# A change to a kernel

A Trainium2 kernel in raw Bass. Each change is traced through the code before it is run; then its result is given, and at the end why.

## The inputs

From the reference program:

~~~python
D_MODEL = 1024
BATCH = 1
SEQ = 256
DEPTH = 2
N_MIXERS = 4
ALPHA = (2 * DEPTH) ** 0.25
BETA = (8 * DEPTH) ** -0.25
LN_EPS = 1e-5
D_FF = 2816
FFN_HALF = 0.5
RET_HEADS = 4
RET_DK = D_MODEL // RET_HEADS
RET_DV = 2 * RET_DK
RET_CHUNK = 128
ROPE_BASE = 10000.0
RET_GN_EPS = 1e-5
S5_WIDTH = D_MODEL
S5_GROUP = 16
S5_GROUPS = S5_WIDTH // S5_GROUP
S5_STATE = 64
S5_CHUNK = 128
S5_DT_MIN = 1e-3
S5_DT_MAX = 1e-1
RW_HEAD = 64
RW_HEADS = D_MODEL // RW_HEAD
RW_DECAY_LORA = 64
RW_AAA_LORA = 64
RW_GATE_LORA = 128
RW_GN_EPS = 64e-5
RW_N_MIX = 6
LRU_WIDTH = D_MODEL
LRU_BLOCKS = 4
LRU_BLOCK = LRU_WIDTH // LRU_BLOCKS
CONV_WIDTH = 4
LRU_C = 8.0
LRU_A_MIN = 0.9
LRU_A_MAX = 0.999
kernel_name = 'hybrid_ret_s5_rwkv7_rglru_trunk'
~~~

The reference program's inputs, by name, type and shape:

~~~text
x: float32 [1, 256, 1024]
ln_g: float32 [2, 3, 1024]
ln_b: float32 [2, 3, 1024]
ffn_w1: float32 [2, 2, 1024, 2816]
ffn_w3: float32 [2, 2, 1024, 2816]
ffn_w2: float32 [2, 2, 2816, 1024]
ret_w_in: float32 [1, 1024, 6144]
ret_w_out: float32 [1, 2048, 1024]
s5_w_in: float32 [1, 1024, 1024]
s5_a_re: float32 [1, 64, 64]
s5_a_im: float32 [1, 64, 64]
s5_b_re: float32 [1, 64, 64, 16]
s5_b_im: float32 [1, 64, 64, 16]
s5_c_re: float32 [1, 64, 16, 64]
s5_c_im: float32 [1, 64, 16, 64]
s5_d: float32 [1, 1024]
s5_log_step: float32 [1, 64]
s5_w_glu: float32 [1, 1024, 1024]
s5_w_out: float32 [1, 1024, 1024]
rw_mu: float32 [0, 6, 1024]
rw_w_r: float32 [0, 1024, 1024]
rw_w_k: float32 [0, 1024, 1024]
rw_w_v: float32 [0, 1024, 1024]
rw_w0: float32 [0, 1024]
rw_w1: float32 [0, 1024, 64]
rw_w2: float32 [0, 64, 1024]
rw_a0: float32 [0, 1024]
rw_a1: float32 [0, 1024, 64]
rw_a2: float32 [0, 64, 1024]
rw_g1: float32 [0, 1024, 128]
rw_g2: float32 [0, 128, 1024]
rw_k_k: float32 [0, 1024]
rw_k_a: float32 [0, 1024]
rw_r_k: float32 [0, 16, 64]
rw_lnx_g: float32 [0, 1024]
rw_lnx_b: float32 [0, 1024]
rw_w_o: float32 [0, 1024, 1024]
lru_w_in: float32 [0, 1024, 2048]
lru_conv_w: float32 [0, 4, 1024]
lru_conv_b: float32 [0, 1024]
lru_w_a: float32 [0, 4, 256, 256]
lru_b_a: float32 [0, 1024]
lru_w_x: float32 [0, 4, 256, 256]
lru_b_x: float32 [0, 1024]
lru_lambda: float32 [0, 1024]
lru_w_out: float32 [0, 1024, 1024]
~~~

## The kernel

This version passes the check below. Parts that the changes do not touch are left out, as marked.

~~~python
from contextlib import ExitStack
import concourse.bass as bass
from concourse import mybir
ALU = mybir.AluOpType
ACT = mybir.ActivationFunctionType
F32 = mybir.dt.float32
F32R = mybir.dt.float32r
P = 128
D = 1024
T = 256
NT = T // P
KD = D // P
DFF = 2816
KF = DFF // P
BLK = 256
NB_FFN = DFF // BLK
HEADS, DK, DV = 4, 256, 512
NB_RET = (2 * HEADS * DK + 2 * HEADS * DV) // 512
ALPHA = 4.0 ** 0.25
LN_EPS = 1e-5
GN_EPS = 1e-5
CH = 2048
RING = 4
PAIRS = 32
NC = T // 2
NPOW = 7
TURN = 6.283185307179586
TURN_PARTS = (6.28125, 1015 / 2 ** 19, -6.516827184555041e-07)
PI_DOWN = 3.1415925
ROUNDER = 12582912.0
CHUNK_FFN = [0, 65, 98, 143]
CHUNK_RET_IN, CHUNK_RET_OUT = 33, 57
CHUNK_S5_IN, CHUNK_GLU, CHUNK_S5_OUT = 131, 135, 139
N_CHUNKS = 176
U_FFN = [0, 24, 35, 48]
U_RET, U_LAST_HEAD, U_S5_IN = 11, 23, 46
_r = _z = 0
def _take(n, split):
    global _r, _z
    at = (_r, _z)
    _r += n
    if split:
        _z += n
    return at
TR_X, TR_FFN = {}, {}
TR_X[0] = _take(4, True)
TR_FFN[0] = _take(NB_FFN, True)
TR_BT = _take(9, False)
TR_X[1] = _take(4, True)
TR_QK = _take(8, False)
TR_HEAD = _take(8, True)
# ... lines 52 to 56 left out
TR_U = _take(2, False)
TR_X[5] = _take(4, True)
TR_FFN[3] = _take(NB_FFN, True)
def n_out_used(n):
    count = 0
    for first, last in ((22, 32), (57, 64), (87, 97), (120, 130), (139, 142), (165, 175)):
        count += max(0, min(n, last - 1) - first + 1)
    return count
def n_u_done(u):
    return u + 1 - (u > U_LAST_HEAD)
def n_sil(u):
    f = max(f for f in range(4) if U_FFN[f] <= u)
    return NB_FFN * f + u - U_FFN[f] + 1
def build(nc, ins, out):
    ctx = ExitStack()
    with ctx:
        def sb(name, shape, dt=F32):
            return ctx.enter_context(nc.sbuf_tensor(name, shape, dt))
        def sem(name):
            return ctx.enter_context(nc.semaphore(name))
# ... lines 77 to 95 left out
        def carve(at, *dims):
            n = 1
            for d in dims:
                n *= d
            v = region[:, at:at + n]
            if len(dims) == 1:
                return v
            if len(dims) == 2:
                v = v.rearrange("p (a b) -> p a b", a=dims[0])
            if len(dims) == 3:
                v = v.rearrange("p (a b c) -> p a b c", a=dims[0], b=dims[1])
            return v
# ... lines 108 to 137 left out
        U = [ctx.enter_context(nc.psum_tensor(f"U{i}", [P, 512], F32)) for i in range(2)]
        TR = [ctx.enter_context(nc.psum_tensor(f"TR{i}", [P, 512], F32)) for i in range(2)]
        A = ctx.enter_context(nc.psum_tensor("A", [P, 2048], F32))
        bank = [A[:, 512 * i:512 * i + 512] for i in range(4)]
        acc = [A[:, 1024 * t:1024 * t + 1024] for t in range(2)]
        bt_dram = nc.dram_tensor("bt_dram", (KD, P, 4 * P), F32).ap()
        ca_dram = nc.dram_tensor("ca_dram", (P, 2, KD, 4 * 16), F32).ap()
        tab_dram = nc.dram_tensor("tab_dram", (KD, P, 2 * 4 * NC), F32).ap()
# ... lines 146 to 179 left out
        y_in, act_gelu, act_hi, act_split = sem("y_in"), sem("act_gelu"), sem("act_hi"), sem("act_split")
        glu_used, glu_done, sig_done = sem("glu_used"), sem("glu_done"), sem("sig_done")
        z_done, z_hi, z_split = sem("z_done"), sem("z_hi"), sem("z_split")
        def gt_part(gt, b, i):
            v = gt[:, 2 * b:2 * b + 2, :] if isinstance(i, int) else gt[:, bass.ds(4 * i + 2 * b, 2), :]
            return v.rearrange("p a n -> p (a n)")
        def by_parity(src, k):
            return src.rearrange("p (k c a) -> p k a c", k=k, a=2)
        def from_parity(gt, k):
            return gt[:, k:k + 2, :].rearrange("p k (c a) -> p k a c", a=2)
# ... lines 190 to 192 left out
            def load(n, i=0, step=0):
                slot = n % RING
                if n >= RING:
                    sp.wait_ge(w_lo, n - RING + 1 + step * i)
                src = ins["wstream"][n] if step == 0 else \
                    ins["wstream"][bass.ds(n + step * i, 1), :, :].rearrange("a p n -> (a p) n")
                sp.dma_start(raw[:, slot, :], src).then_inc(raw_in[slot], 16)
            def loads(first, last):
                turns = (last - first) // RING
                with sp.Fori(0, turns) as i:
                    for k in range(RING):
                        load(first + k, i, RING)
                for n in range(first + turns * RING, last):
                    load(n)
# ... lines 207 to 227 left out
            def load_bt(kt):
                b = kt % 2
                if kt >= 2:
                    sp.wait_ge(bu_done, kt - 1)
                sp.dma_start(bt[:, b].rearrange("p a n -> p (a n)"), bt_dram[kt]).then_inc(bt_in[b], 16)
            def load_tab(kt):
                b = kt % 2
                if kt >= 2:
                    sp.wait_ge(g_im, kt - 1)
                    for m in (3, 2):
                        sp.wait_ge(prod_done[m], kt - 1)
                sp.dma_start(tab[:, b].rearrange("p a n -> p (a n)"), tab_dram[kt]).then_inc(tab_in[b], 16)
            def load_ct(kt):
                b = kt % 2
                if kt >= 2:
                    sp.wait_ge(y_done, kt - 1)
                sp.dma_start(ct[:, b, 0:2, :], ins["s5_c"][kt]).then_inc(ct_in[b], 16)
                for g in range(2):
                    half = slice(64 * g, 64 * g + 64)
                    for ri in range(2):
                        sp.dma_start(ct[half, b, 2 + ri, :].rearrange("p (i g n) -> p i g n", i=4, g=2)[:, :, g, :],
                                     ca_dram[half, ri, kt, :].rearrange("p (i n) -> p i n", i=4))\
                          .then_inc(ct_in[b], 16)
# ... lines 251 to 275 left out
        def _(pe):
            def w_row(n, k, cols):
                at = n % RING
                return [w[:, at, k * cols[1] + cols[0]:k * cols[1] + cols[0] + 512]
                        for w in (w_hi_sb, w_lo_sb)]
            def product(o, a_hi, a_lo, b_hi, b_lo, start, stop, **group):
                pe.matmul(o, a_hi, b_hi, start=start, stop=False, **group)
                pe.matmul(o, a_hi, b_lo, start=False, stop=False, **group)
                return pe.matmul(o, a_lo, b_hi, start=False, stop=stop, **group)
# ... lines 285 to 337 left out
            def begin_tr(r, i=0, dr=0):
                if r >= 2:
                    pe.wait_ge(t_free[r % 2], r // 2 + dr * i)
# ... lines 341 to 353 left out
            def split_x(l, t, h):
                r = TR_X[l][0] + 2 * t + h
                pe.wait_ge(t_free[r % 2], r // 2 + 1)
            def transpose_g(f, b, i=0):
                r = TR_FFN[f][0] + b
                begin_tr(r, i, 1)
                for t in range(NT):
                    pe.wait_ge(u_free[t], U_FFN[f] + b + 1 + 2 * i)
                for j in range(2):
                    for t in range(NT):
                        last = pe.transpose(TR[r % 2][:, 256 * j + P * t:256 * j + P * t + P],
                                            sil[:, t, P * j:P * j + P], ident[:, :])
                last.then_inc(t_done, 1)
# ... lines 367 to 373 left out
                def gt_ready(b):
                    r = TR_FFN[f][0] + b
                    pe.wait_ge(t_free[r % 2], r // 2 + 1)
# ... lines 377 to 411 left out
            def warm_up(n):
                for _ in range(n):
                    pe.matmul(U[1][:, 0:BLK], sil[:, 0, 0:P], sil[:, 0, :], start=True, stop=True)
# ... lines 415 to 417 left out
            def transpose_qk(b, t):
                r = TR_QK[0] + 2 * b + t
                begin_tr(r)
                pe.wait_ge(rot_done, 2 * b + t + 1)
                for m in range(4):
                    last = pe.transpose(TR[r % 2][:, P * m:P * m + P], rot[t][:, m // 2, m % 2, :], ident[:, :])
                last.then_inc(t_done, 1)
            def scores(h):
                if h == 0:
                    for r in (TR_QK[0] + 6, TR_QK[0] + 7):
                        pe.wait_ge(t_free[r % 2], r // 2 + 1)
                else:
                    pe.wait_ge(sc_masked, h)
                for j, cols in ((0, slice(0, 256)), (1, slice(128, 256))):
                    o = bank[0][:, 0:256] if j == 0 else bank[0][:, 256:384]
                    for d in range(2):
                        last = pe.matmul(o, kt_[:, 2 * h + d, P * j:P * j + P], qt[:, 2 * h + d, cols],
                                         start=d == 0, stop=d == 1)
                last.then_inc(sc_done, 1)
            def o_bank(h, t):
                return U[t][:, :] if h == HEADS - 1 else bank[1 + t]
            def attend(h):
                pe.wait_ge(sc_masked, h + 1)
                for t in range(NT):
                    pe.wait_ge(u_free[t], U_RET + 4 + 2 * h + 1)
                if h == HEADS - 1:
                    for t in range(NT):
                        pe.wait_ge(u_free[t], U_LAST_HEAD)
                elif h >= 1:
                    pe.wait_ge(o_read, 2 * h)
                pe.matmul(o_bank(h, 0), s_sb[:, 0, :], v_sb[:, 0, :], start=True, stop=True).then_inc(o_done, 1)
                pe.matmul(o_bank(h, 1), s_sb[:, 1, :], v_sb[:, 0, :], start=True, stop=False)
                pe.matmul(o_bank(h, 1), s_sb[:, 2, :], v_sb[:, 1, :], start=False, stop=True).then_inc(o_done, 1)
            def transpose_head(h):
                for t in range(NT):
                    r = TR_HEAD[0] + 2 * h + t
                    begin_tr(r)
                    pe.wait_ge(og_done, 2 * h + t + 1)
                    for m in range(4):
                        last = pe.transpose(TR[r % 2][:, P * m:P * m + P], og[:, t, P * m:P * m + P], ident[:, :])
                    last.then_inc(t_done, 1)
            for b in range(NB_RET):
                def between_tiles():
                    if 1 <= b <= 4:
                        transpose_qk(b - 1, 1)
                    if b == 5:
                        scores(0)
                    if b >= 6 and b % 2 == 0:
                        attend(b // 2 - 3)
                    if b >= 7 and b % 2 == 1:
                        scores((b - 5) // 2)
                        transpose_head((b - 7) // 2)
# ... lines 470 to 504 left out
            def transpose_u(t):
                r = TR_U[0] + t
                begin_tr(r)
                pe.wait_ge(u_free[t], U_S5_IN + 1)
                for k in range(4):
                    last = pe.transpose(TR[r % 2][:, P * k:P * k + P], gs[:, t, P * k:P * k + P], ident[:, :])
                last.then_inc(t_done, 1)
            def b_u(kt):
                pe.wait_ge(bt_in[kt % 2], 16 * (kt // 2 + 1))
                pe.wait_ge(upad_ready, kt + 1)
                if kt >= 2:
                    pe.wait_ge(bu_read, kt - 1)
                for ri in range(2):
                    for a in range(2):
                        last = pe.matmul(bank[2 * (kt % 2) + ri], bt[:, kt % 2, 2 * a + ri, :],
                                         upad[:, a].rearrange("p q n -> p (q n)"), start=a == 0, stop=a == 1)
                last.then_inc(bu_done, 1)
# ... lines 522 to 545 left out
            def glu(b, kds):
                for kd in kds:
                    n = CHUNK_GLU + 2 * (kd // 4) + b
                    if kd % 4 == 0:
                        pe.wait_ge(w_lo, n + 1)
# ... lines 551 to 562 left out
                    if kd == 3:
                        last.then_inc(glu_used, 1)
            b_u(2)
            for kt in range(KD):
# ... lines 567 to 580 left out
        def _(act):
            def prep(n, i=0, step=0, used=True):
                if n >= N_CHUNKS:
                    return
                slot = n % RING
                act.wait_ge(raw_in[slot], 16 * (n // RING + 1) + 4 * step * i)
                if not used:
                    act.wait_ge(out_used, n_out_used(n - RING))
                act.activation(w_hi_sb[:, slot, :], raw[:, slot, :], ACT.Copy).then_inc(w_hi, 1)
            def split_x(l, t):
                for h in range(2):
                    r = TR_X[l][0] + 2 * t + h
                    act.wait_ge(t_done, r + 1)
                    act.activation(xt_hi[:, 4 * h:4 * h + 4, P * t:P * t + P],
                                   TR[r % 2][:, :].rearrange("p (k n) -> p k n", k=4), ACT.Copy)\
                       .then_inc(t_hi, 1)
            def scale_x(l, t):
                act.activation(x[:, t, :], x[:, t, :], ACT.Copy, scale=ALPHA).then_inc(x_scaled, 1)
            def load_gb(norm):
                if norm > 0:
                    act.wait_ge(x_ready, 4 * norm)
                for j, name in enumerate(("ln_g", "ln_b")):
                    act.dma_start(gb[:, j, :], ins[name][norm:norm + 1, :].to_broadcast([P, D]))\
                       .then_inc(gb_in, 16)
            def open_stage(l, n, norm):
                if l == 0:
                    s5_exp_dt()
                    s5_trig()
                split_x(l, 0)
                if l == 0:
                    for m in range(2):
                        act.wait_ge(start_in[m], 16)
                        act.activation(w_hi_sb[:, m, 0:CH // 2], raw[:, m, 0:CH // 2], ACT.Copy).then_inc(start_hi, 1)
                        act.wait_ge(raw_in[m], 16)
                        act.activation(w_hi_sb[:, m, CH // 2:CH], raw[:, m, CH // 2:CH], ACT.Copy).then_inc(w_hi, 1)
                scale_x(l, 0)
                if l > 0:
                    prep(n + 2, used=False)
                if l == 1:
                    ret_constants()
                split_x(l, 1)
                scale_x(l, 1)
                if l == 0:
                    prep(n + 2)
                prep(n + 3)
                if norm is not None:
                    load_gb(norm)
            def silu_half(u, t, i=0):
                act.wait_ge(u_done[t], n_u_done(u) + 2 * i)
                act.activation(sil[:, t, :], U[t][:, 0:BLK], ACT.Silu).then_inc(sil_done[t], 1)
            def split_g(f, b, i=0):
                r = TR_FFN[f][0] + b
                act.wait_ge(t_done, r + 1 + 2 * i)
                act.activation(gt_part(gt_hi, b, i), TR[r % 2][:, :], ACT.Copy).then_inc(t_hi, 1)
            def ffn(f, l, norm, late=None):
                n, u = CHUNK_FFN[f], U_FFN[f]
                open_stage(l, n, norm)
                silu_half(u, 0)
                with act.Fori(0, (NB_FFN - 1) // 2) as i:
                    for b in (1, 2):
                        silu_half(u + b - 1, 1, i)
                        prep(n + 2 * b + 2, i, 4)
                        prep(n + 2 * b + 3, i, 4)
                        split_g(f, b - 1, i)
                        silu_half(u + b, 0, i)
                n += 2 * NB_FFN
                silu_half(u + NB_FFN - 1, 1)
                prep(n + 2)
                prep(n + 3)
                split_g(f, NB_FFN - 1)
                prep(n + 4, used=False)
                for p in range(4):
                    prep(n + 5 + 2 * p, used=False)
                    prep(n + 6 + 2 * p, used=False)
                    if late:
                        late(p)
            def s5_exp_dt():
                act.wait_ge(small_in, 16)
                act.activation(small[:, 3, :], small[:, 2, :], ACT.Exp).then_inc(p_dt, 1)
            def s5_trig():
                act.wait_ge(p_theta, 1)
                act.activation(small[:, 11, :], small[:, 4, :], ACT.Exp)
                act.activation(small[:, 12, :], small[:, 10, :], ACT.Sin)
                act.activation(small[:, 13, :], small[:, 10, :], ACT.Sin, scale=0.5).then_inc(p_trig, 1)
            def store_bt(p):
                for kt in (2 * p, 2 * p + 1):
                    r, b = TR_BT[0] + kt, kt % 2
                    act.wait_ge(t_done, r + 1)
                    if kt >= 2:
                        act.wait_ge(bt_out_free[b], 16 * (kt // 2))
                    act.activation(bt_out[:, b, :], TR[r % 2][:, :], ACT.Copy).then_inc(t_free[r % 2], 1)
                    act.wait_ge(t_free[r % 2], r // 2 + 1)
                    act.dma_start(bt_dram[kt], bt_out[:, b, :]).then_inc(bt_out_free[b], 16)
                if p < 3:
                    return
                r = TR_BT[0] + KD
                act.wait_ge(t_done, r + 1)
                act.activation(s5_t.rearrange("p k n -> p (k n)"), TR[r % 2][:, 0:16 * KD], ACT.Copy)\
                   .then_inc(t_free[r % 2], 1)
                act.wait_ge(p_ca, 2)
                act.dma_start(ca_dram.rearrange("p a k n -> p (a k n)"),
                              ca.rearrange("p a b n -> p (a b n)")).then_inc(ca_stored, 16)
            def ret_constants():
                for b in range(2):
                    act.wait_ge(bt_out_free[b], 16 * 4)
                act.wait_ge(ca_stored, 16)
                act.wait_ge(t_free[(TR_BT[0] + KD) % 2], (TR_BT[0] + KD) // 2 + 1)
                act.dma_start(cossin.rearrange("p a t n -> p (a t n)"), ins["cossin"]).then_inc(ret_const_in, 16)
                act.dma_start(masks.rearrange("p h a n -> p (h a n)"), ins["masks"]).then_inc(ret_const_in, 16)
            ffn(0, 0, 0, late=store_bt)
            def move_qk(b, t):
                r = TR_QK[0] + 2 * b + t
                act.wait_ge(t_done, r + 1)
                dst = qt if b < 2 else kt_
                j = 4 * (b % 2)
                act.activation(dst[:, j:j + 4, P * t:P * t + P],
                               TR[r % 2][:, :].rearrange("p (k n) -> p k n", k=4), ACT.Copy)\
                   .then_inc(t_free[r % 2], 1)
            def take_vg(b, t):
                if b < 4:
                    return
                h = (b - 4) // 2
                act.wait_ge(u_done[t], n_u_done(U_RET + b))
                if b % 2 == 0:
                    if h >= 1:
                        act.wait_ge(o_done, 2 * h)
                    act.activation(v_sb[:, t, :], U[t][:, :], ACT.Copy).then_inc(u_free[t], 1)
                else:
                    if h >= 1:
                        act.wait_ge(og_done, 2 * (h - 1) + t + 1)
                    act.activation(g_sb[:, t, :], U[t][:, :], ACT.Silu).then_inc(u_free[t], 1)
            def split_head(h):
                for t in range(NT):
                    r = TR_HEAD[0] + 2 * h + t
                    act.wait_ge(t_done, r + 1)
                    act.activation(gt_hi[:, 4 * h:4 * h + 4, P * t:P * t + P],
                                   TR[r % 2][:, :].rearrange("p (k n) -> p k n", k=4), ACT.Copy)\
                       .then_inc(t_hi, 1)
            n = CHUNK_RET_IN
            open_stage(1, n, 1)
            take_vg(0, 0)
            for b in range(1, NB_RET):
                if b <= 4:
                    move_qk(b - 1, 0)
                take_vg(b - 1, 1)
                if b < 5:
                    act.wait_ge(u_done[1], n_u_done(U_RET + b - 1))
                prep(n + 2 * b + 2)
                prep(n + 2 * b + 3)
                if b <= 4:
                    move_qk(b - 1, 1)
                if b >= 7 and b % 2 == 1:
                    split_head((b - 7) // 2)
                take_vg(b, 0)
            take_vg(NB_RET - 1, 1)
            n = CHUNK_RET_OUT
            prep(n + 2)
            prep(n + 3)
            split_head(HEADS - 1)
            for m in range(4, 10):
                prep(n + m, used=False)
            ffn(1, 2, 2)
            ffn(2, 3, 3)
            n = CHUNK_S5_IN
            open_stage(4, n, None)
            for t in range(NT):
                act.wait_ge(u_done[t], n_u_done(U_S5_IN))
                act.activation(gs[:, t, :], U[t][:, :], ACT.Copy).then_inc(u_free[t], 1)
            for t in range(NT):
                r = TR_U[0] + t
                act.wait_ge(t_done, r + 1)
                act.activation(ut[:, 0:4, :].rearrange("p k (a c) -> p k a c", a=2)[:, :, :, 64 * t:64 * t + 64],
                               by_parity(TR[r % 2][:, :], 4), ACT.Copy).then_inc(t_free[r % 2], 1)
            def pad_u(kt):
                if kt == 0:
                    for r in (TR_U[0], TR_U[0] + 1):
                        act.wait_ge(t_free[r % 2], r // 2 + 1)
                    act.wait_ge(zeroed, 1)
                else:
                    if kt == 4:
                        for h in range(2):
                            act.wait_ge(u_free[h], U_S5_IN + 2)
                    act.wait_ge(bu_done, kt)
                for i in range(4):
                    rows = slice(32 * i, 32 * i + 32)
                    last = act.activation(upad[rows, :, i, :], ut[rows, kt, :].rearrange("p (a n) -> p a n", a=2),
                                          ACT.Copy)
                last.then_inc(upad_ready, 1)
            pad_u(0)
            prep(n + 4)
            prep(n + 5)
            for h in range(2):
                act.wait_ge(u_done[h], n_u_done(U_S5_IN + 1))
                act.activation(ut[:, 4 + 2 * h:6 + 2 * h, :].rearrange("p k (a c) -> p k a c", a=2),
                               by_parity(U[h][:, :], 2), ACT.Copy)\
                   .then_inc(u_free[h], 1)
                pad_u(h + 1)
            prep(n + 6)
            prep(n + 7)
            def gelu_y(kt):
                act.wait_ge(y_in, kt + 1)
                act.activation(ut[:, kt, :], sil[:, kt % 2, :], ACT.Gelu_apprx_tanh).then_inc(act_gelu, 1)
                act.wait_ge(act_gelu, kt + 1)
                act.activation(xt_hi[:, kt, :], ut[:, kt, :], ACT.Copy).then_inc(act_hi, 1)
            pad_u(3)
            for kt in range(KD):
                if kt + 4 < KD:
                    pad_u(kt + 4)
                gelu_y(kt)
            act.wait_ge(h_im, KD)
            act.wait_ge(h_re, KD)
            load_gb(4)
            n = CHUNK_GLU + 4
            for b in range(2):
                act.wait_ge(glu_used, b + 1)
                prep(n + b)
            def sigmoid(j):
                act.wait_ge(glu_done, j + 1)
                act.activation(rotin[:, j, :], bank[j], ACT.Sigmoid).then_inc(sig_done, 1)
            def split_z(j):
                act.wait_ge(z_done, j + 1)
                act.activation(from_parity(gt_hi, 2 * j),
                               rotin[:, j, :].rearrange("p (k a c) -> p k a c", k=2, a=2), ACT.Copy)\
                   .then_inc(z_hi, 1)
            for j in range(4):
                sigmoid(j)
                if j == 2:
                    prep(n + 2)
                split_z(j)
            prep(n + 3)
            n = CHUNK_S5_OUT
            for m in range(4, 6):
                prep(n + m, used=False)
            ffn(3, 5, 5)
        @block.vector
        def _(dve):
            chain = [0]
            n_var = [0]
            def link(ins_):
                chain[0] += 1
                ins_.then_inc(dve_chain, 1)
                dve.wait_ge(dve_chain, chain[0])
            def prep(n, i=0, step=0):
                if n >= N_CHUNKS:
                    return
                slot = n % RING
                dve.wait_ge(w_hi, n + 1 + step * i)
                dve.tensor_tensor(w_lo_sb[:, slot, :], raw[:, slot, :], w_hi_sb[:, slot, :].bitcast(F32),
                                  ALU.subtract).then_inc(w_lo, 1)
            def split(dst, hi, r, z, i=0):
                dve.wait_ge(t_hi, z + 1 + 2 * i)
                src = TR[r % 2][:, :]
                if len(dst.shape) == 3:
                    src = src.rearrange("p (k n) -> p k n", k=4)
                dve.tensor_tensor(dst, src, hi.bitcast(F32), ALU.subtract).then_inc(t_free[r % 2], 1)
            def split_x(l, t):
                for h in range(2):
                    r, z = (v + 2 * t + h for v in TR_X[l])
                    split(xt_lo[:, 4 * h:4 * h + 4, P * t:P * t + P],
                          xt_hi[:, 4 * h:4 * h + 4, P * t:P * t + P], r, z)
            halves = [slice(512 * h, 512 * h + 512) for h in range(2)]
            def norm_sum(k, t, h, factor):
                cols = halves[h]
                if h == 0:
                    dve.wait_ge(x_scaled, 2 * k + t + 1)
                dve.wait_ge(acc_done, 4 * k + 2 * t + h + 1)
                link(dve.scalar_tensor_tensor(out=x[:, t, cols], in0=acc[t][:, cols], scalar=factor,
                                              in1=x[:, t, cols], op0=ALU.mult, op1=ALU.add))
                return dve.bn_stats(stats[:, t, 6 * h:6 * h + 6], x[:, t, cols])
            def norm_end(k, t, statistics):
                st = stats[:, t, :]
                link(statistics)
                link(dve.bn_aggr(st[:, 12:14], st[:, 0:12]))
                n_var[0] += 1
                dve.tensor_scalar(st[:, 14:15], st[:, 13:14], LN_EPS, None, ALU.add).then_inc(var_ready, 1)
                dve.wait_ge(gb_in, 32 * (k + 1))
                at = chain[0]
                for cols in halves:
                    chain[0] += 1
                    dve.scalar_tensor_tensor(out=x[:, t, cols], in0=x[:, t, cols], scalar=st[:, 12:13],
                                             in1=gb[:, 0, cols], op0=ALU.subtract, op1=ALU.mult)\
                       .then_inc(dve_chain, 1)
                dve.wait_ge(rstd_ready, n_var[0])
                for h, cols in enumerate(halves):
                    dve.wait_ge(dve_chain, at + h + 1)
                    dve.scalar_tensor_tensor(out=x[:, t, cols], in0=x[:, t, cols], scalar=st[:, 15:16],
                                             in1=gb[:, 1, cols], op0=ALU.mult, op1=ALU.add)\
                       .then_inc(x_ready, 1)
            def norm(k, factor, split_0=None):
                norm_sum(k, 0, 0, factor)
                norm_end(k, 0, norm_sum(k, 0, 1, factor))
                norm_sum(k, 1, 0, factor)
                if split_0:
                    split_0()
                norm_end(k, 1, norm_sum(k, 1, 1, factor))
            def open_stage(l, n, factor, first_read):
                if l > 0:
                    norm(l - 1, factor, split_0=lambda: split_x(l, 0))
                else:
                    split_x(0, 0)
                    for m in range(2):
                        for half, done, lo in ((0, start_hi, start_lo), (1, w_hi, w_lo)):
                            cols = slice(CH // 2 * half, CH // 2 * (half + 1))
                            dve.wait_ge(done, m + 1)
                            dve.tensor_tensor(w_lo_sb[:, m, cols], raw[:, m, cols], w_hi_sb[:, m, cols].bitcast(F32),
                                              ALU.subtract).then_inc(lo, 1)
                split_x(l, 1)
                if l > 0:
                    dve.wait_ge(w_lo, n + 2)
                prep(n + 2)
                first_read()
                prep(n + 3)
            def gate(u, t, i=0):
                dve.wait_ge(sil_done[t], n_sil(u) + 2 * i)
                dve.tensor_tensor(sil[:, t, :], sil[:, t, :], U[t][:, BLK:2 * BLK], ALU.mult)\
                   .then_inc(u_free[t], 1)
            def split_g(f, b, i=0):
                r, z = (v + b for v in TR_FFN[f])
                split(gt_part(gt_lo, b, i), gt_part(gt_hi, b, i), r, z, i)
            def ffn(f, l, factor):
                n, u = CHUNK_FFN[f], U_FFN[f]
                open_stage(l, n, factor, lambda: gate(u, 0))
                with dve.Fori(0, (NB_FFN - 1) // 2) as i:
                    for b in (1, 2):
                        gate(u + b - 1, 1, i)
                        prep(n + 2 * b + 2, i, 4)
                        prep(n + 2 * b + 3, i, 4)
                        split_g(f, b - 1, i)
                        gate(u + b, 0, i)
                n += 2 * NB_FFN
                gate(u + NB_FFN - 1, 1)
                prep(n + 2)
                prep(n + 3)
                split_g(f, NB_FFN - 1)
                for m in range(4, 12):
                    prep(n + m)
            def tt(out_, a, b, op):
                return dve.tensor_tensor(out_, a, b, op)
            are, aim, dt = small[:, 0, :], small[:, 1, :], small[:, 3, :]
            def s5_theta():
                dve.wait_ge(small_in, 16)
                tt(small[:, 18, :], are, are, ALU.mult)
                link(tt(small[:, 19, :], aim, aim, ALU.mult))
                link(tt(small[:, 17, :], small[:, 18, :], small[:, 19, :], ALU.add))
                link(dve.reciprocal(small[:, 17, :], small[:, 17, :]))
                dve.wait_ge(p_dt, 1)
                tt(small[:, 4, :], dt, are, ALU.mult)
                link(tt(small[:, 5, :], dt, aim, ALU.mult))
                link(dve.tensor_scalar(small[:, 6, :], small[:, 5, :], 1.0 / TURN, ROUNDER, ALU.mult, ALU.add))
                link(dve.tensor_scalar(small[:, 7, :], small[:, 6, :], ROUNDER, None, ALU.subtract))
                src = small[:, 5, :]
                for j, part in enumerate(TURN_PARTS):
                    link(dve.scalar_tensor_tensor(out=small[:, 8 + j, :], in0=small[:, 7, :], scalar=-part,
                                                  in1=src, op0=ALU.mult, op1=ALU.add))
                    src = small[:, 8 + j, :]
                dve.tensor_scalar(small[:, 10, :], small[:, 10, :], -PI_DOWN, PI_DOWN, ALU.max, ALU.min)\
                   .then_inc(p_theta, 1)
            dve.memset(sil[:, 0, :], 0.0).then_inc(warm_ready, 1)
            s5_theta()
            ffn(0, 0, 0.5)
            def rotate(b, t):
                if b >= 4:
                    return
                dve.wait_ge(u_done[t], n_u_done(U_RET + b))
                src = U[t][:, :].rearrange("p (h a n) -> p h a n", h=2, a=2)
                cos, sin = (cossin[:, j, t, :].unsqueeze(1).to_broadcast([P, 2, P]) for j in range(2))
                if b == 0 and t == 0:
                    dve.wait_ge(ret_const_in, 32)
                if b or t:
                    dve.wait_ge(rot_done, 2 * b + t)
                dve.tensor_tensor(rtmp[:, 0], src[:, :, 0], cos, ALU.mult)
                dve.tensor_tensor(rtmp[:, 1], src[:, :, 1], sin, ALU.mult)
                dve.tensor_tensor(rtmp[:, 2], src[:, :, 0], sin, ALU.mult)
                dve.tensor_tensor(rtmp[:, 3], src[:, :, 1], cos, ALU.mult).then_inc(u_free[t], 1)
                dve.wait_ge(u_free[t], U_RET + b + 1)
                if b:
                    dve.wait_ge(t_done, TR_QK[0] + 2 * b + t - 1)
                dve.tensor_tensor(rot[t][:, :, 0, :], rtmp[:, 0], rtmp[:, 1], ALU.subtract)
                dve.tensor_tensor(rot[t][:, :, 1, :], rtmp[:, 2], rtmp[:, 3], ALU.add).then_inc(rot_done, 1)
            def mask_scores(h):
                dve.wait_ge(sc_done, h + 1)
                if h >= 1:
                    dve.wait_ge(o_done, 2 * h)
                dve.tensor_tensor(s_sb[:, 0:2, :].rearrange("p a n -> p (a n)"), bank[0][:, 0:256],
                                  masks[:, h].rearrange("p a n -> p (a n)"), ALU.mult)
                dve.tensor_tensor(s_sb[:, 2, :], bank[0][:, 256:384], masks[:, h, 0, :], ALU.mult)\
                   .then_inc(sc_masked, 1)
            def norm_head(h, t):
                o = U[t][:, :] if h == HEADS - 1 else bank[1 + t]
                st = stats[:, t, :]
                dve.wait_ge(o_done, 2 * h + t + 1)
                if h >= 1:
                    dve.wait_ge(t_done, TR_HEAD[0] + 2 * (h - 1) + t + 1)
                link(dve.bn_stats(st[:, 0:6], o))
                link(dve.bn_aggr(st[:, 12:14], st[:, 0:6]))
                n_var[0] += 1
                dve.tensor_scalar(st[:, 14:15], st[:, 13:14], GN_EPS, None, ALU.add).then_inc(var_ready, 1)
                dve.wait_ge(u_free[t], U_RET + 5 + 2 * h + 1)
                read = u_free[t] if h == HEADS - 1 else o_read
                dve.scalar_tensor_tensor(out=og[:, t, :], in0=o, scalar=st[:, 12:13], in1=g_sb[:, t, :],
                                         op0=ALU.subtract, op1=ALU.mult).then_inc(read, 1)
                dve.wait_ge(read, U_LAST_HEAD + 1 if h == HEADS - 1 else 2 * h + t + 1)
                dve.wait_ge(rstd_ready, n_var[0])
                dve.tensor_scalar(og[:, t, :], og[:, t, :], st[:, 15:16], None, ALU.mult).then_inc(og_done, 1)
            def split_head(h):
                for t in range(NT):
                    r, z = (v + 2 * h + t for v in TR_HEAD)
                    split(gt_lo[:, 4 * h:4 * h + 4, P * t:P * t + P],
                          gt_hi[:, 4 * h:4 * h + 4, P * t:P * t + P], r, z)
            n = CHUNK_RET_IN
            open_stage(1, n, 0.5, lambda: rotate(0, 0))
            for b in range(1, NB_RET):
                rotate(b - 1, 1)
                prep(n + 2 * b + 2)
                prep(n + 2 * b + 3)
                if b >= 5 and b % 2 == 1:
                    mask_scores((b - 5) // 2)
                if b >= 7 and b % 2 == 1:
                    split_head((b - 7) // 2)
                if b >= 6 and b % 2 == 0:
                    for t in range(NT):
                        norm_head(b // 2 - 3, t)
                rotate(b, 0)
            n = CHUNK_RET_OUT
            prep(n + 2)
            prep(n + 3)
            for t in range(NT):
                norm_head(HEADS - 1, t)
            split_head(HEADS - 1)
            for m in range(4, 9):
                prep(n + m)
            ffn(1, 2, 1.0)
            ffn(2, 3, 0.5)
            n = CHUNK_S5_IN
            open_stage(4, n, 0.5, lambda: None)
            prep(n + 4)
            prep(n + 5)
            def turn_in(kt):
                cos, nsin = (tab[:, kt % 2, j, :] for j in range(2))
                re, im = bank[2 * (kt % 2)], bank[2 * (kt % 2) + 1]
                dve.wait_ge(tab_in[kt % 2], 16 * (kt // 2 + 1))
                dve.wait_ge(bu_done, kt + 1)
                if kt >= 1:
                    dve.wait_ge(g_im, kt)
                for m, (a, w) in enumerate(((re, cos), (im, nsin), (im, cos), (re, nsin))):
                    last = tt(rotin[:, m, :], a, w, ALU.mult)
                last.then_inc(bu_read, 1)
            def recur(kt):
                dve.wait_ge(bu_read, kt + 1)
                tt(rotin[:, 0, :], rotin[:, 0, :], rotin[:, 1, :], ALU.subtract)
                link(tt(rotin[:, 2, :], rotin[:, 2, :], rotin[:, 3, :], ALU.add))
                for j, (done, used) in enumerate(((g_re, prod_done[3]), (g_im, prod_done[2]))):
                    if kt >= 1:
                        dve.wait_ge(used, kt)
                    for q in range(4):
                        pair, at = 4 * kt + q, slice(NC * q, NC * q + NC)
                        last = dve.tensor_tensor_scan(
                            gs[:, j, at], s5_abar[:, 2, pair:pair + 1].to_broadcast([P, NC]),
                            rotin[:, 2 * j, at], 0.0, ALU.mult, ALU.add)
                    last.then_inc(done, 1)
            def turn_out_re(kt):
                dve.wait_ge(prod_done[1], kt + 1)
                if kt >= 1:
                    dve.wait_ge(y_done, kt)
                tt(h_sb[:, 0, :, 1:NC + 1], *(prod[:, m, :].rearrange("p (q n) -> p q n", q=4) for m in (0, 1)),
                   ALU.add).then_inc(h_re, 1)
            def add_du(kt):
                dve.wait_ge(y_done, kt + 1)
                if kt >= 2:
                    dve.wait_ge(act_gelu, kt - 1)
                dve.scalar_tensor_tensor(out=sil[:, kt % 2, :], in0=ut[:, kt, :], scalar=s5_d[:, kt:kt + 1],
                                         in1=U[kt % 2][:, 0:256], op0=ALU.mult, op1=ALU.add)\
                   .then_inc(y_in, 1)
            def split_act(kt):
                dve.wait_ge(act_hi, kt + 1)
                tt(xt_lo[:, kt, :], ut[:, kt, :], xt_hi[:, kt, :].bitcast(F32), ALU.subtract)\
                    .then_inc(act_split, 1)
            for kt in range(KD):
                turn_in(kt)
                if kt >= 1:
                    turn_out_re(kt - 1)
                recur(kt)
                if kt == KD - 1:
                    prep(n + 6)
                if kt >= 2:
                    add_du(kt - 2)
                if kt >= 3:
                    split_act(kt - 3)
            turn_out_re(KD - 1)
            prep(n + 7)
            for kt in (KD - 2, KD - 1):
                add_du(kt)
                split_act(kt - 1)
            split_act(KD - 1)
            for b in range(2):
                prep(n + 8 + b)
            for j in range(4):
                z = rotin[:, j, :]
                dve.wait_ge(sig_done, j + 1)
                tt(z, ut[:, 2 * j:2 * j + 2, :].rearrange("p k n -> p (k n)"), z, ALU.mult).then_inc(z_done, 1)
                if j == 2:
                    prep(n + 10)
                dve.wait_ge(z_hi, j + 1)
                tt(from_parity(gt_lo, 2 * j), z.rearrange("p (k a c) -> p k a c", k=2, a=2),
                   from_parity(gt_hi, 2 * j).bitcast(F32), ALU.subtract).then_inc(z_split, 1)
            prep(n + 11)
            prep(CHUNK_S5_OUT + 4)
            ffn(3, 5, 1.0)
            norm(5, 0.5)
        @block.gpsimd
        def _(pool):
            def tt(out_, a, b, op):
                return pool.tensor_tensor(out_, a, b, op)
            chain = [0]
            def link(ins_):
                chain[0] += 1
                ins_.then_inc(pool_chain, 1)
                pool.wait_ge(pool_chain, chain[0])
            n_var = [0]
            def prep(n):
                slot = n % RING
                pool.wait_ge(w_hi, n + 1)
                pool.wait_ge(w_lo, n)
                tt(w_lo_sb[:, slot, :], raw[:, slot, :], w_hi_sb[:, slot, :].bitcast(F32), ALU.subtract)\
                    .then_inc(w_lo, 1)
            def rsqrt(norms):
                for _ in range(norms):
                    for t in range(NT):
                        n_var[0] += 1
                        pool.wait_ge(var_ready, n_var[0])
                        tt(stats[:, t, 15:16], stats[:, t, 14:15], minus_half[:, :], ALU.pow)\
                            .then_inc(rstd_ready, 1)
            are, aim = small[:, 0, :], small[:, 1, :]
            def s5_factors():
                s = lambda j: small[:, j, :]
                pool.wait_ge(p_trig, 1)
                mag, sin, sin_half = s(11), s(12), s(13)
                cos, am1, den, t0, t1 = s(14), s(15), s(17), s(18), s(19)
                ar, ai = s5_abar[:, 0, :], s5_abar[:, 1, :]
                link(tt(t0, sin_half, sin_half, ALU.mult))
                link(pool.tensor_scalar(cos, t0, -2.0, 1.0, ALU.mult, ALU.add))
                tt(ai, mag, sin, ALU.mult)
                link(tt(ar, mag, cos, ALU.mult))
                link(pool.tensor_scalar(am1, ar, 1.0, None, ALU.subtract))
                tt(t0, am1, are, ALU.mult)
                link(tt(t1, ai, aim, ALU.mult))
                link(tt(t0, t0, t1, ALU.add))
                link(tt(s(20), t0, den, ALU.mult))
                tt(t0, ai, are, ALU.mult)
                link(tt(t1, am1, aim, ALU.mult))
                link(tt(t0, t0, t1, ALU.subtract))
                link(tt(s(21), t0, den, ALU.mult))
                pool.tensor_copy(s5_pow[:, 0, 0, :], cos)
                link(pool.tensor_scalar(s5_pow[:, 1, 0, :], sin, -1.0, None, ALU.mult))
                for k in range(1, NPOW + 1):
                    c, ns = s5_pow[:, 0, k - 1, :], s5_pow[:, 1, k - 1, :]
                    tt(t0, c, c, ALU.mult)
                    tt(t1, ns, ns, ALU.mult)
                    link(tt(s(22), c, ns, ALU.mult))
                    tt(s5_pow[:, 0, k, :], t0, t1, ALU.subtract)
                    link(tt(s5_pow[:, 1, k, :], s(22), s(22), ALU.add))
                tt(s5_abar[:, 2, :], mag, mag, ALU.mult).then_inc(p_f, 1)
            pool.memset(minus_half[:, :], -0.5)
            pool.memset(unit[:, 0, :], 1.0)
            link(pool.memset(unit[:, 1, :], 0.0))
            link(pool.memset(bz.rearrange("p a b c -> p (a b c)"), 0.0))
            s5_factors()
            pool.wait_ge(p_f, 1)
            pool.wait_ge(b_landed, 48)
            def times(factor, a, put, ops=(ALU.subtract, ALU.add)):
                f_re, f_im = (v.unsqueeze(2).to_broadcast([P, PAIRS, 16]) for v in factor)
                for ri, other in enumerate((1, 0)):
                    tt(bprod[:, 0], f_re, a[:, ri], ALU.mult)
                    link(tt(bprod[:, 1], f_im, a[:, other], ALU.mult))
                    put(ri, bprod[:, 0], bprod[:, 1], ops[ri])
            def put_diagonal(ri, a, b, op):
                for g in range(2):
                    half = slice(64 * g, 64 * g + 64)
                    step = tt(bz[half, ri, :, 16 * g:16 * g + 16], a[half], b[half], op)
                link(step)
            abar = (s5_abar[:, 0, :], s5_abar[:, 1, :])
            times((small[:, 20, :], small[:, 21, :]), b_in,
                  lambda ri, a, b, op: link(tt(bbar[:, ri], a, b, op)))
            times(abar, bbar, put_diagonal)
            for ri in range(2):
                for g in range(2):
                    half = slice(64 * g, 64 * g + 64)
                    step = pool.tensor_copy(bz[half, 2 + ri, :, 16 * g:16 * g + 16], bbar[half, ri])
            step.then_inc(bz_ready, 1)
            pool.wait_ge(bz_ready, 1)
            zeros = unit[:, 1, 0:1].unsqueeze(2).to_broadcast([P, PAIRS, 16])
            tt(c_cmp[:, 1], zeros, c_cmp[:, 1], ALU.subtract).then_inc(p_ca, 1)
            pool.wait_ge(p_ca, 1)
            tt(bprod[:, 0], abar[0].unsqueeze(2).to_broadcast([P, PAIRS, 16]), c_cmp[:, 0], ALU.mult)
            link(tt(bprod[:, 1], abar[1].unsqueeze(2).to_broadcast([P, PAIRS, 16]), c_cmp[:, 1], ALU.mult))
            link(tt(ca[:, 0], bprod[:, 0], bprod[:, 1], ALU.add))
            tt(bprod[:, 0], abar[1].unsqueeze(2).to_broadcast([P, PAIRS, 16]), c_cmp[:, 0], ALU.mult)
            link(tt(bprod[:, 1], abar[0].unsqueeze(2).to_broadcast([P, PAIRS, 16]), c_cmp[:, 1], ALU.mult))
            tt(ca[:, 1], bprod[:, 0], bprod[:, 1], ALU.subtract).then_inc(p_ca, 1)
            prep(CHUNK_RET_IN + 1)
            rsqrt(1 + HEADS)
            prep(CHUNK_FFN[1] + 1)
            rsqrt(1)
            pool.wait_ge(x_ready, 8)
            pool.memset(ct.rearrange("p a b n -> p (a b n)"), 0.0)
            pool.memset(upad.rearrange("p a q n -> p (a q n)"), 0.0)
            pool.memset(h_sb[:, :, :, 0:1], 0.0).then_inc(zeroed, 1)
            per_table = 3 * NPOW
            base = chain[0]
            def build_table(b, i):
                c, ns = (tab[:, b, j, :].rearrange("p (q t) -> p q t", q=4) for j in range(2))
                at = base + per_table * b + 2 * per_table * i
                if not isinstance(i, int):
                    pool.wait_ge(tab_stored[b], 16 * i)
                one, zero = (unit[:, j, :].unsqueeze(2) for j in range(2))
                tt(c[:, :, 0:1], one, one, ALU.mult)
                tt(ns[:, :, 0:1], zero, one, ALU.mult).then_inc(pool_chain, 1)
                for k in range(NPOW):
                    m = 1 << k
                    pairs = slice(4 * b, 4 * b + 4) if isinstance(i, int) else bass.ds(8 * i + 4 * b, 4)
                    pc, pns = (s5_pow[:, j, k + 1, pairs].unsqueeze(2).to_broadcast([P, 4, m]) for j in range(2))
                    tmp = [rotin[:, j, 0:4 * m].rearrange("p (q t) -> p q t", q=4) for j in range(4)]
                    pool.wait_ge(pool_chain, at + 1 + 3 * k)
                    tt(tmp[0], c[:, :, 0:m], pc, ALU.mult)
                    tt(tmp[1], ns[:, :, 0:m], pns, ALU.mult)
                    tt(tmp[2], c[:, :, 0:m], pns, ALU.mult)
                    tt(tmp[3], ns[:, :, 0:m], pc, ALU.mult).then_inc(pool_chain, 1)
                    pool.wait_ge(pool_chain, at + 2 + 3 * k)
                    tt(c[:, :, m:2 * m], tmp[0], tmp[1], ALU.subtract).then_inc(pool_chain, 1)
                    tt(ns[:, :, m:2 * m], tmp[2], tmp[3], ALU.add)\
                        .then_inc(pool_chain if k < NPOW - 1 else tab_built, 1)
            for b in range(2):
                build_table(b, 0)
            prep(CHUNK_FFN[2] + 1)
            rsqrt(1)
            with pool.Fori(1, KD // 2) as i:
                for b in range(2):
                    build_table(b, i)
            prep(CHUNK_S5_IN + 1)
            rsqrt(1)
            def make_tm(kt):
                if kt >= 5:
                    pool.wait_ge(y_done, kt - 4)
                tt(tm[kt % 5].rearrange("p (b n) -> p b n", b=8), s5_t[:, kt, :].unsqueeze(1).to_broadcast([P, 8, 16]),
                   bd_mask.rearrange("p (b n) -> p b n", b=8), ALU.mult).then_inc(tm_ready, 1)
            pool.wait_ge(mask_in, 16)
            pool.wait_ge(tab_built, KD)
            for kt in range(5):
                make_tm(kt)
            for kt in range(KD):
                cos, nsin = (tab[:, kt % 2, j, :] for j in range(2))
                for m, w, j in ((0, cos, 0), (3, nsin, 0), (1, nsin, 1), (2, cos, 1)):
                    if m in (0, 1):
                        pool.wait_ge((g_re, g_im)[j], kt + 1)
                    if kt >= 1:
                        pool.wait_ge((h_re, h_re, h_im, h_im)[m], kt)
                    tt(prod[:, m, :], w, gs[:, j, :], ALU.mult).then_inc(prod_done[m], 1)
                if kt >= 1:
                    pool.wait_ge(y_done, kt)
                if 5 <= kt + 1 < KD:
                    make_tm(kt + 1)
                pool.wait_ge(prod_done[3], kt + 1)
                pool.wait_ge(prod_done[2], kt + 1)
                tt(h_sb[:, 1, :, 1:NC + 1], *(prod[:, m, :].rearrange("p (q n) -> p q n", q=4) for m in (3, 2)),
                   ALU.subtract).then_inc(h_im, 1)
            prep(CHUNK_FFN[3] + 1)
            rsqrt(2)
def _chunks_in(w):
    import numpy as np
    n = w.shape[1] // 512
    a = w.reshape(2, 4, 128, n, 512).transpose(3, 0, 2, 1, 4)
    return np.ascontiguousarray(a).reshape(2 * n, 128, 2048)
def _chunks_out(w):
    import numpy as np
    n = w.shape[0] // 256
    return np.ascontiguousarray(w.reshape(n, 2, 128, 1024).transpose(0, 2, 1, 3)).reshape(n, 128, 2048)
def _interleave(a, b, n):
    import numpy as np
    k = a.shape[0]
    return np.stack([a.reshape(k, -1, n), b.reshape(k, -1, n)], axis=2).reshape(k, -1)
def _lay_out(inp):
    import numpy as np
    f = np.float32
    parts = []
    def ffn(i, j):
        parts.append(_chunks_in(_interleave(inp["ffn_w1"][i, j], inp["ffn_w3"][i, j], 256)))
        parts.append(_chunks_out(inp["ffn_w2"][i, j]))
# ... lines 1268 to 1278 left out
    def states(a):
        a = a.reshape(32, 2, 64, *a.shape[2:])
        return np.ascontiguousarray(np.moveaxis(a, 0, 2)).reshape(128, 32, *a.shape[3:])
# ... lines 1282 to 1309 left out
def kernel(**inputs):
    import numpy as np
    import concourse.bacc as bacc
    from concourse.bass_utils import run_bass_kernel_spmd
    nc = bacc.Bacc("TRN2", target_bir_lowering=False, num_devices=1, dynamic_dma_scratch_size=1024)
    laid = {k: np.ascontiguousarray(v) for k, v in _lay_out({k: np.asarray(v) for k, v in inputs.items()}).items()}
    ins = {k: nc.dram_tensor(f"in_{k}", v.shape, F32, kind="ExternalInput").ap() for k, v in laid.items()}
    out = nc.dram_tensor("out", (T, D), F32, kind="ExternalOutput").ap()
    build(nc, ins, out)
    r = run_bass_kernel_spmd(nc, [{f"in_{k}": v for k, v in laid.items()}], core_ids=[0])
    return r.results[0]["out"].reshape(1, T, D)
~~~

## The check

Each version is built for the chip and then run in the instruction-level simulator with its race detector on. The run must end, and the outputs must be finite and agree with the reference within bounds. A version can fail by a data race, a semaphore race, a deadlock, NaN or inf, wrong values, a read of memory that it has not written, or a refusal by the build. The simulator fills memory that was never written with NaN and refuses most reads of bytes that still belong to an earlier tile.

## Change 1, to the kernel above

~~~diff
--- before.py
+++ after.py
@@ -786,14 +786,16 @@
             for kt in range(KD):
                 if kt + 4 < KD:
                     pad_u(kt + 4)
+                if kt == KD - 1:
+                    act.wait_ge(glu_used, 1)
+                    prep(CHUNK_GLU + 4)
                 gelu_y(kt)
             act.wait_ge(h_im, KD)
             act.wait_ge(h_re, KD)
             load_gb(4)
             n = CHUNK_GLU + 4
-            for b in range(2):
-                act.wait_ge(glu_used, b + 1)
-                prep(n + b)
+            act.wait_ge(glu_used, 2)
+            prep(n + 1)
             def sigmoid(j):
                 act.wait_ge(glu_done, j + 1)
                 act.activation(rotin[:, j, :], bank[j], ACT.Sigmoid).then_inc(sig_done, 1)
@@ -1068,12 +1070,12 @@
                     split_act(kt - 3)
             turn_out_re(KD - 1)
             prep(n + 7)
+            prep(n + 8)
             for kt in (KD - 2, KD - 1):
                 add_du(kt)
                 split_act(kt - 1)
             split_act(KD - 1)
-            for b in range(2):
-                prep(n + 8 + b)
+            prep(n + 9)
             for j in range(4):
                 z = rotin[:, j, :]
                 dve.wait_ge(sig_done, j + 1)
~~~

### Trace

1. The hunks in order.
 - ACT, kt loop: at `kt == KD - 1`, before `gelu_y(7)`, it adds `act.wait_ge(glu_used, 1)` and `prep(CHUNK_GLU + 4)`. This touches glu_used, raw_in, w_hi, and raw and w_hi_sb in the slot of chunk 139.
 - ACT, after `load_gb(4)`: the two-trip loop becomes `act.wait_ge(glu_used, 2)` and `prep(n + 1)`, chunk 140.
 - DVE, after `prep(n + 7)`: adds `prep(n + 8)` ahead of the `add_du`/`split_act` tail. This touches w_hi, w_lo, raw, w_hi_sb and w_lo_sb.
 - DVE, after `split_act(KD - 1)`: the two-trip loop becomes `prep(n + 9)`.

2. Chunk numbers and slots. On ACT, CHUNK_GLU + 4 = 139, and 139 % 4 = 3. On DVE, n = CHUNK_S5_IN = 131, so n + 8 = 139 and n + 9 = 140. Both engines still handle 139 and then 140, once each, so the numbering agrees.

3. Is slot 3 of w_hi_sb free when ACT writes it? Its last tenant is chunk 135 = CHUNK_GLU + 0, read by `glu(0, ...)` for kd 0..3, with `if kd == 3: last.then_inc(glu_used, 1)`. The first glu_used count closes that reuse if b = 0 is issued first, as the old loop also required. The PE call sites lie in lines 567-580, left out. For chunk 140 the slot is 0, chunk 136's, and `act.wait_ge(glu_used, 2)` covers it.

4. Is raw slot 3 filled? `act.wait_ge(raw_in[slot], 16 * (n // RING + 1) ...)` asks for 16·35 = 560. The load of chunk 139 itself waits `w_lo` >= 136, which DVE's `prep(n + 4)` gives before the kt loop. Where SP places that load is left out; nothing further can be claimed there.

5. Can glu_used reach 1 before `gelu_y(7)`? It needs the activations of kd 0..3. DVE issues `split_act(kt - 3)` for kt >= 3, so `split_act(3)` runs in trip 6. The remaining conditions are in the omitted PE lines. On the printed lines this wait does not by itself form a cycle.

6. DVE's new order, by hand. Trip 2 does `add_du(0)`, trip 5 does `add_du(3)`, trip 7 does `add_du(5)` and `split_act(4)`. Each `add_du` increments y_in once, so y_in = 6 at loop end. Then come `turn_out_re(7)`, `prep(138)` and now `prep(139)`, and only then `add_du(6)`. DVE's prep opens with `dve.wait_ge(w_hi, n + 1 + step * i)`, here w_hi >= 140. The Trainium skill's VectorE page does not let a later op overtake a blocked wait: its PSUM page calls that queue strict FIFO. So `add_du(6)` is behind w_hi = 140.

7. ACT's new order, by hand. Trip 0 does `pad_u(4)`, `gelu_y(0)`; trip 3 does `pad_u(7)`, `gelu_y(3)`; trip 6 does only `gelu_y(6)`; trip 7 does the glu_used wait, `prep(139)`, then `gelu_y(7)`. `gelu_y(6)` opens with `act.wait_ge(y_in, kt + 1)`, i.e. y_in >= 7.

8. Does anything else supply either count? y_in is incremented only in `add_du`, and the seventh increment is `add_du(6)`. w_hi is incremented once per chunk by ACT: the two opening second halves and each prep. Before trip 7 the last is `prep(n + 7)` = 138, so w_hi = 139. The 140th is the prep of chunk 139, placed after `gelu_y(6)`. Pool's `prep` only waits on w_hi and increments w_lo. Thus ACT sits at y_in = 6 waiting for 7, and DVE sits at w_hi = 139 waiting for 140.

9. The old order as a control: ACT finished `gelu_y(7)` before chunk 139, while DVE ran `add_du(6)`, `add_du(7)` and the splits before waiting on w_hi 140. Neither wait faced the other. Moving only the DVE prep past the tail, or ACT's prep past `gelu_y(6)`, determines the cycle; the chosen spot is one trip too late for DVE's spot.

10. Remaining places. DVE `prep(n + 9)` waits w_hi >= 141, which follows ACT's `prep(n + 1)`; it is never reached. Pool's `h_im` depends on y_done from PE, not on these waits, and Pool increments neither y_in nor w_hi, so Pool cannot release either engine. No new operand or buffer is introduced, and no unordered access appears ahead of the block.

11. Weighing. The glu_used reuse closes on the printed lines, with PE placement unseen. The ACT/DVE cycle, `gelu_y(6)` waiting for `add_du(6)` behind `prep(139)`, and that prep waiting for ACT's `prep(139)` behind `gelu_y(6)`, holds on every schedule. The forecast is that the run stops with both engines waiting for ever, before any bad value or race is produced.

Verdict before the run: it deadlocks (chance of passing: 2 in 100).

### Result

The version deadlocked.

~~~text
DeadlockException: Deadlock detected!
simulate(): machine quiescent with 43 timeline(s) still parked — deadlock:
  core 0 I-3578: parked on SemWait { wait: SyncWait { sync_type: semaphore, id: 179, ant_name: Some("act_split"), wait_mode: sem_ge_imm, wait_value: Some(6), wait_reg: None }, receive_overhead_ns: 29 }
  core 0 I-3596: parked on Device
~~~

## Trying a fix

Step 8 found the ACT/DVE cycle. I-3578 waits for `act_split` 6: the loop ends at 5 with `split_act(4)`, and `split_act(5)` is stranded behind DVE's early `prep(n + 8)`. That prep must follow `add_du(6)`; the message stops at I-3596, "parked on Device".

~~~diff
--- before.py
+++ after.py
@@ -1071,8 +1071,8 @@
             turn_out_re(KD - 1)
             prep(n + 7)
-            prep(n + 8)
             for kt in (KD - 2, KD - 1):
                 add_du(kt)
                 split_act(kt - 1)
+            prep(n + 8)
             split_act(KD - 1)
             prep(n + 9)
~~~

`add_du(6)` now releases `gelu_y(6)`, after which ACT can raise `w_hi` to 140; DVE then preps chunk 139 before `split_act(7)`, still ahead of its old place. `act_split` reaches 7 before that wait. The remaining risk is the left-out PE order: `glu_used` must reach 1 without `split_act(7)`. A PE already waiting for a sixth split has likely passed kd 3. Slots and counts are unchanged, so a pass is expected. Chance of passing: 92 in 100.

The patched version passed the check.

The run confirms that moving DVE's `prep(n + 8)` cures the deadlock; the patched version was not run on a chip. ACT's early prep stays. DVE's advance is given up except ahead of `split_act(7)`. Directly after `add_du(6)` would break the printed cycle too, but no run tried that here. The try's reading of PE as the engine waiting for a sixth split, with kd 3 passed, guesses at left-out lines.

## Why change 1 failed

The deciding rule is in the code: each engine's program order with its waits. An in-order engine must not wait for a count ahead of the increment that the count's producer needs first. Before the change DVE issued its whole `add_du` tail ahead of its wait for `w_hi` 140. A chip would hang too (not run); the Trainium skill's page on debugging hangs lists unsatisfiable semaphore waits as a cause.

The trace in hindsight. Steps 6 to 8 decided it, by the right cause; their counts (y_in 6, w_hi 139) hold.

Step 9 is false: "Moving only the DVE prep past the tail, or ACT's prep past `gelu_y(6)`, determines the cycle". DVE's prep after the tail leaves no such cycle, and ACT's new spot makes none with the old DVE order. The early DVE prep alone makes it: ACT's old spot, after `gelu_y(7)`, is behind `gelu_y(6)` too.

Step 6 credits the VectorE page with "does not let a later op overtake a blocked wait"; the strict FIFO statement it uses is on the PSUM page. Step 8's "only waits on w_hi and increments w_lo" leaves out Pool's `pool.wait_ge(w_lo, n)`; nothing turns on it.

Step 11's "closes on the printed lines" overstates step 3, which made the reuse conditional on left-out PE call sites, though the same sentence calls PE's placement unseen.

Steps 3 to 5 rested on left-out PE and SP lines. The passing run of the patched version shows that glu_used reaches 1 before `gelu_y(7)` there and that chunk 139 loads.

To carry over. When a wait, or the increment that it needs, is moved on in-order engines that feed each other, count each semaphore at the new spots and check that the consumer's wait does not stand ahead of an increment of its own engine that the producer needs before its own step. Moving one of the two is enough to make such a cycle.
